# A change to a kernel

A Trainium2 kernel in raw Bass. Each change is traced through the code before it is run; then its result is given, and at the end why.

## The inputs

From the reference program:

~~~python
D_MODEL = 1024
BATCH = 1
SEQ = 256
DEPTH = 1
MEM_LEN = 256
HEAD_DIM = 64
N_HEADS = D_MODEL // HEAD_DIM
N_KV_GROUPS = 4
HEADS_PER_GROUP = N_HEADS // N_KV_GROUPS
CMP_BLOCK = 32
CMP_STRIDE = 16
SEL_BLOCK = 64
SEL_TOP_N = 16
WINDOW = 512
Q_BLOCK = 128
SEL_Q_CHUNK = 16
CONV_CH = D_MODEL
CONV_WIDTH = 31
X_HEADS = 4
X_HEAD_DIM = D_MODEL // X_HEADS
D_FF = int(math.ceil(8 * D_MODEL / 3 / 256)) * 256
REL_BUCKETS = 32
REL_MAX_DIST = 128
EPS = 1e-6
SPLIT_SIZES = (
    2 * CONV_CH,
    N_HEADS * HEAD_DIM,
    N_KV_GROUPS * HEAD_DIM,
    N_KV_GROUPS * HEAD_DIM,
    N_KV_GROUPS * HEAD_DIM,
    N_KV_GROUPS * HEAD_DIM,
    N_KV_GROUPS * HEAD_DIM,
    N_KV_GROUPS * HEAD_DIM,
    3 * N_HEADS,
    D_MODEL,
    D_MODEL,
)
N_IN = sum(SPLIT_SIZES)
SPLIT_POINTS = tuple(int(v) for v in np.cumsum(SPLIT_SIZES)[:-1])
D_MIX = D_MODEL
D_A = D_MIX // 2
D_B = D_MIX - D_A
A_GROUPS = 8
A_GROUP_DIM = D_A // A_GROUPS
CHUNK = 128
B_HEADS = 8
N_KEYS = 128
def setup_inputs(seed=0):
    out = dict(first_inputs(seed))
    for name, value in second_inputs(seed + 1).items():
        if name != "x":
            out[name + "_2"] = value
    return out
def setup_inputs(seed=0):
    import zlib
    import numpy as np
    out = dict(_drawn_inputs(seed))
    spreads = {}
    factors = {'norm_mix_g': 3.104,
     'conv_ln_g': 2.726,
     'norm_x_g': 6.649,
     'ln_v_g_2': 10.55,
     'ln_v_b_2': 9.861,
     'b_spatial_2': 10.412,
     'out_norm_a_g_2': 10.774,
     'out_norm_b_g_2': 10.305,
     'norm2_g_2': 9.936,
     'final_norm_g_2': 8.178,
     'conv_dw_b': 3.234,
     'conv_ln_b': 4.726,
     'norm_ffn_g': 4.305}
    for name, (base, spread) in spreads.items():
        noise = np.random.default_rng([zlib.crc32(name.encode()), seed]).standard_normal(out[name].shape)
        drawn = base * np.exp(spread * noise) if base else spread * noise
        out[name] = __import__('jax').numpy.asarray(drawn.astype(out[name].dtype))
    for name, factor in factors.items():
        out[name] = (out[name] * factor).astype(out[name].dtype)
    return out
~~~

## The kernel

This version passes the check below. Parts that the changes do not touch are left out, as marked.

~~~python
from contextlib import ExitStack
import math
import numpy as np
import concourse.bass as bass
from concourse import mybir
F32 = mybir.dt.float32
F32R = mybir.dt.float32r
BF16 = mybir.dt.bfloat16
U32 = mybir.dt.uint32
ALU = mybir.AluOpType
ACT = mybir.ActivationFunctionType
AX = mybir.AxisListType.X
P = 128
S = 256
TT = S // P
D = 1024
KC = D // P
# ... lines 18 to 25 left out
NCMP = (S - CMP_BLOCK) // CMP_STRIDE + 1
# ... lines 27 to 46 left out
def build(nc, stream, xT_d, memT_d, cols_d, dw_d, onehot_d, relb_d, pos_d, w1_d, w2_d, ident_d, iota_d,
          lnv_d, rope_d, wsT_d, bs_d, lc_d, skT_d, fg_d, out_d):
    ctx = ExitStack()
    with ctx:
        def sb(name, shape, dt=F32):
            return ctx.enter_context(nc.sbuf_tensor(name, shape, dt))
        def sem(name):
            return ctx.enter_context(nc.semaphore(name))
        raw = sb("ring_raw", [P, RING, D])
        w_hi = sb("ring_hi", [P, RING, D], F32R)
        w_lo = sb("ring_lo", [P, RING, D], F32R)
# ... lines 58 to 71 left out
        sums = sb("row_sum", [P, 2, 6])
        rinv = sb("row_scale", [P, 2, 6])
# ... lines 74 to 97 left out
        vx = at(25600, TT, D)
# ... lines 99 to 112 left out
        whole = [at(10240, D), at(26624, D)]
# ... lines 114 to 158 left out
        fin = at(0, TT, D)
        fsq = at(2048, TT, D)
        fg = hot[:].rearrange("p q t i -> p (q t i)")
        bank = [ctx.enter_context(nc.psum_tensor(f"bank{b}", [P, 512], F32)) for b in range(8)]
# ... lines 163 to 208 left out
        y_split = sem("y_split")
        wout_bank = sem("wout_bank")
        conv_var = sem("conv_var")
        conv_squares = sem("conv_squares")
        conv_ln = sem("conv_ln")
        conv_act = sem("conv_act")
        y_ready = sem("y_ready")
        xs = sem("xs")
        xs_max = sem("xs_max")
        xs_rinv = sem("xs_rinv")
        xs_scaled = sem("xs_scaled")
        xpt = sem("xpt")
        xo_done = sem("xo_done")
        xo_ready = sem("xo_ready")
        xo_bank = sem("xo_bank")
        hid_hi = sem("hid_hi")
        hid_ready = sem("hid_ready")
        stat_ready = sem("stat_ready")
        stat_std = sem("stat_std")
        ln2 = sem("ln2")
        mixed = sem("mixed")
        roped = sem("roped")
        qk_t = sem("qk_t")
        s2 = sem("s2")
        s2_exp = sem("s2_exp")
        p2t = sem("p2t")
        o2 = sem("o2")
        mix_ready = sem("mix_ready")
        mix_t = sem("mix_t")
        mix_split = sem("mix_split")
        wout2_bank = sem("wout2_bank")
        ffn_bank = sem("ffn_bank")
        sk_s = sem("sk_s")
        routed = sem("routed")
        route_t = sem("route_t")
        c_exp = sem("c_exp")
        c_sub = sem("c_sub")
        steps_built = sem("steps_built")
        tile_act = sem("tile_act")
        hot_built = sem("hot_built")
        hot_ready = sem("hot_ready")
        wall_ps = sem("wall_ps")
# ... lines 251 to 257 stand in the diff
        (O_MEM, O_MIX, O_XV, O_CONV, O_Y, O_X, O_XO, O_FFN, O_2, O_MIX2, O_PEER, O_EXP) = range(12)
        WHOLE = [U["gattn"] + n for n in range(2, 16, 2)]
        FIRST_USE = [U[n] for n in ("xk", "uconv", "xv", "pwout", "pwout", "xq", "xo", "ffn", "va", "wout2", "wq2", "expert_u")]
        FROM_PSUM = (O_Y, O_XO, O_MIX2)
        READY = [KC * (k + 1 - sum(f < k for f in FROM_PSUM)) for k in range(12)]
        (N_MIX, N_X, N_FFN, N_2, N_PEER) = range(5)
        SUMMED = (N_MIX, N_X, N_PEER)
        SQUARED = [1 + KC * (k - 1) for k in range(6)]
        RELEASED = {O_MIX: 0, O_XV: KC - 1, O_EXP: 2 * (KC - 1)}
        uses, filled, base = [0] * 8, {}, {}
        def pwout_unit(kind, n):
            return U["pwout"] + PWOUT.index((kind, n))
        def emptied(eng, name):
            b, n = filled[name]
            eng.wait_ge(bank_free[b], n)
        block = ctx.enter_context(nc.Block())
        @block.sync
        def _(sp):
            def load(u, slot, guarded):
                if guarded:
                    sp.wait_ge(lo_ready, u - RING + 1)
                src = stream[u] if isinstance(u, int) else stream[bass.ds(u, 1)].rearrange("a p n -> p (a n)")
                sp.dma_start(raw[:, slot, :], src).then_inc(landed[slot], 16)
            for half in range(2):
                c = slice(half * KC // 2, (half + 1) * KC // 2)
                sp.dma_start(hf[:, c, :], memT_d[:, c, :]).then_inc(mem_in[half], 16)
                load(half, half, False)
            for u in range(2, RING):
                load(u, u, False)
            body = (UNITS - RING) // RING
            with sp.Fori(0, body) as i:
                for s in range(RING):
                    load(i * RING + (RING + s), s, True)
            for u in range(RING * (body + 1), UNITS):
                load(u, u % RING, True)
# ... lines 293 to 299 stand in the diff
        def _(pe):
            def take(b, name=None):
                if uses[b]:
                    pe.wait_ge(bank_free[b], uses[b])
                uses[b] += 1
                if name is not None:
                    filled[name] = (b, uses[b])
            def drained(*banks):
                for b in banks:
                    pe.wait_ge(bank_free[b], uses[b])
            def unit(u):
                pe.wait_ge(lo_ready, u + 1)
            def three(out, wh, wl, xh, xl, start, stop, **kw):
                pe.matmul(out, wh, xh, start=start, stop=False, **kw)
                pe.matmul(out, wh, xl, start=False, stop=False, **kw)
                return pe.matmul(out, wl, xh, start=False, stop=stop, **kw)
            def chunk_ready(k, c):
                pe.wait_ge(opnd_ready, READY[k] - KC + c + 1)
            def project_whole(u, b, name):
                unit(u)
                take(b, name)
                for c in range(KC):
                    m = pe.matmul(bank[b][:, 0:S], whole[u // 2 % 2][:, c * P:(c + 1) * P], hf[:, c, :], start=c == 0, stop=c == KC - 1)
                m.then_inc(unit_done, 1)
            def project_cols(u, b, name=None, first=None, last=False):
                s = u % RING
                if u:
                    unit(u)
                else:
                    pe.wait_ge(first_half_lo, 1)
                take(b, name)
                for c in range(KC):
                    c0 = slice(c * P, (c + 1) * P)
                    if u == 0 and c == KC // 2:
                        unit(u)
                    if first is not None:
                        chunk_ready(first, c)
                    m = three(bank[b][:, 0:S], w_hi[:, s, c0], w_lo[:, s, c0], a_hi[:, c, :], a_lo[:, c, :],
                              c == 0, c == KC - 1)
                    if last and c < KC - 1:
                        m.then_inc(opnd_used, 1)
                m.then_inc(unit_done, 1)
            def chunk_of(u, b, c):
                c0 = slice(c * P, (c + 1) * P)
# ... lines 344 to 361 left out
            def row_unit(u0, j, b, first=None):
                s = (u0 + j) % RING
                unit(u0 + j)
                for k in range(2):
# ... lines 366 to 368 left out
                    n0 = slice(k * 512, (k + 1) * 512)
                    for t in range(TT):
                        t0 = slice(t * P, (t + 1) * P)
                        o = bank[b + t][:, :]
                        pe.matmul(o, a_hi[:, c, t0], w_hi[:, s, n0], start=c == 0, stop=False)
                        pe.matmul(o, a_hi[:, c, t0], w_lo[:, s, n0], start=False, stop=False)
                        m = pe.matmul(o, a_lo[:, c, t0], w_hi[:, s, n0], start=False, stop=c == KC - 1)
                m.then_inc(unit_done, 1)
            def row_unit_high_first(u, b, k):
                s = u % RING
                unit(u)
                def products(c, x, ws, start):
                    n0 = slice(c * 512, (c + 1) * 512)
                    for t in range(TT):
                        for i, w in enumerate(ws):
                            m = pe.matmul(bank[b + t][:, :], x[:, c, t * P:(t + 1) * P], w[:, s, n0], start=start and i == 0, stop=False)
# ... lines 385 to 461 left out
            def head(hh):
                c, s = hh // 2, hh % 2
                return c, slice(s * HD, (s + 1) * HD), 2 * (c // 4) + s, c // 4
            def nsa_scores(pair):
# ... lines 466 to 468 left out
                for b, kT in enumerate((ksT, kwT)):
                    for q0, n in ((slice(0, P), slice(0, P)), (slice(P, S), slice(P, 3 * P))):
# ... lines 471 to 491 left out
            def nsa_values(pair):
# ... lines 493 to 498 left out
                for b in range(2):
                    for kt in range(2):
                        for hh in both:
                            c, r, g, gp = head(hh)
                            v0 = slice(b * 256 + g * HD, b * 256 + (g + 1) * HD)
                            n = (slice(0, S), slice(S, S + P))[kt]
# ... lines 505 to 528 left out
            def gate_half(n, half):
# ... lines 530 to 533 left out
                for c in range(half * KC // 2, (half + 1) * KC // 2):
                    c0 = slice(c * P, (c + 1) * P)
# ... lines 536 to 566 left out
            def rows_out(u, n, xh, xl, name, landed_bank):
# ... lines 568 to 571 left out
                for c in range(KC):
                    c0 = slice(c * P, (c + 1) * P)
# ... lines 574 to 648 left out
            def ffn_up(u, slot, b, free):
# ... lines 650 to 652 left out
                for c in range(KC):
                    c0 = slice(c * P, (c + 1) * P)
# ... lines 655 to 657 left out
            def ffn_down(u, slot, f, par, first=False, last=False):
                pe.wait_ge(lo_ready, u + 1)
                pe.wait_ge(hid_ready, f + 1)
                for c in range(KC):
                    c0 = slice(c * P, (c + 1) * P)
# ... lines 663 to 727 left out
            def scores2(pair):
                for h in (2 * pair, 2 * pair + 1):
                    take(4 + h % 2, ("s2", h))
                for t in range(TT):
                    for h in (2 * pair, 2 * pair + 1):
                        r = slice((h % 2) * HD2, (h % 2 + 1) * HD2)
# ... lines 734 to 747 left out
            def values2(h):
# ... lines 749 to 755 left out
                for t in range(TT):
                    o = slice(t * S + n * HD2, t * S + (n + 1) * HD2)
# ... lines 758 to 837 left out
            def expert_up(u, slot, b, free):
                pe.wait_ge(lo_ready, u + 1)
                pe.wait_ge(bank_free[b], free)
                for c in range(KC):
                    c0 = slice(c * P, (c + 1) * P)
# ... lines 843 to 885 left out
            def down_half(slot, par, t, half, last=False):
                t0 = slice(t * P, (t + 1) * P)
                n0 = slice(half * 512, (half + 1) * 512)
                o = bank[2 * t + half][:, :]
                pe.matmul(o, h_hi[:, par, t0], w_hi[:, slot, n0], start=False, stop=False, skip_group_check=True)
                pe.matmul(o, h_hi[:, par, t0], w_lo[:, slot, n0], start=False, stop=False, skip_group_check=True)
                return pe.matmul(o, h_lo[:, par, t0], w_hi[:, slot, n0], start=False, stop=last, skip_group_check=True)
# ... lines 893 to 899 left out
            def last_two(u, n):
                for t in range(TT):
                    for half in range(2):
# ... lines 903 to 907 left out
                        m.then_inc(fin_bank, 1)
# ... lines 909 to 916 left out
        def _(pool):
# ... lines 918 to 924 left out
            pool.memset(ones[:], 1.0 / D).then_inc(init, 1)
# ... lines 926 to 944 left out
            for kv, (name, src) in enumerate((("kc", kcT), ("vc", vcT))):
                for j in range(2):
                    emptied(pool, (name, j))
                for odd in range(2):
                    r = slice(odd * HD, (odd + 1) * HD)
# ... lines 950 to 955 left out
            for hh in range(NH):
                s = hh % 2
                if s and hh < NH - 1:
                    pool.wait_ge(scale_ready, hh + 1)
                    pool.wait_ge(exped, hh + 1)
                    for b in range(3):
                        for t in range(TT):
                            n0, n1 = [(0, P), (P, 384)][t] if b < 2 else (t * NCMP, (t + 1) * NCMP)
                            v = prob[:, s, 384 * b + n0:384 * b + n1]
                            ins = pool.tensor_scalar(v, v, rinv[:, s, 2 * b + t:2 * b + t + 1], 1.0, ALU.mult, ALU.mult)
# ... lines 966 to 983 left out
            for h in range(XH):
                pool.wait_ge(xs_rinv, h + 1)
                emptied(pool, ("xs", h))
                for t in range(TT):
                    v = xprob[:, h % 2, t * S:(t + 1) * S]
                    ins = pool.tensor_scalar(v, v, rinv[:, h % 2, t:t + 1], 1.0, ALU.mult, ALU.mult)
# ... lines 990 to 1000 left out
            for n in range(BLOCKS):
# ... lines 1002 to 1004 left out
                for j in range(TB):
                    token = slice(n * TB + j, n * TB + j + 1)
# ... lines 1007 to 1009 left out
            pool.dma_start(fg, fg_d.to_broadcast([P, D])).then_inc(fg_in, 16)
        @block.scalar
        def _(act):
            rounded, seq = [0], [0]
            def hi(u, slot):
# ... lines 1015 to 1018 left out
                act.activation(dst, raw[:, slot, :], ACT.Copy).then_inc(hi_ready, 1)
# ... lines 1020 to 1023 left out
            def after(ins):
                ins.then_inc(act_seq, 1)
                seq[0] += 1
                act.wait_ge(act_seq, seq[0])
# ... lines 1028 to 1030 left out
            def copy_cols(name, n, dst, scale=1.0, func=ACT.Copy):
                from_unit(U[name] + n)
                b, _ = filled[(name, n)]
                act.activation(dst, bank[b][:, 0:S], func, scale=scale).then_inc(bank_free[b], 1)
            def copy_rows(name, first, dst, scale=1.0, func=ACT.Copy):
                from_unit(first + 3)
                for t in range(TT):
                    b, _ = filled[(name, t)]
                    act.activation(dst[t], bank[b][:, :], func, scale=scale).then_inc(bank_free[b], 1)
# ... lines 1040 to 1044 left out
            def squares(c):
                act.activation(sq[:, c, :], xT[:, c, :], ACT.Square).then_inc(norm_sq, 1)
# ... lines 1047 to 1051 left out
            def operand(k, source, ready):
                hi_to(FIRST_USE[k] + RING - 2)
                for c in range(KC):
# ... lines 1055 to 1059 left out
                    act.activation(a_hi[:, c, :], source(c), ACT.Copy).then_inc(opnd_hi, 1)
# ... lines 1061 to 1066 left out
            for half in range(2):
                act.wait_ge(mem_in[half], 16)
                for c in range(half * KC // 2, (half + 1) * KC // 2):
                    act.activation(a_hi[:, c, :], hf[:, c, :], ACT.Copy).then_inc(opnd_hi, 1)
                if half == 0:
                    act.wait_ge(landed[0], 16)
                    act.activation(w_hi[:, 0, 0:D // 2], raw[:, 0, 0:D // 2], ACT.Copy).then_inc(first_half_hi, 1)
                    act.activation(w_hi[:, 0, D // 2:D], raw[:, 0, D // 2:D], ACT.Copy).then_inc(hi_ready, 1)
# ... lines 1075 to 1077 left out
            for j in range(8):
# ... lines 1079 to 1081 left out
                if j == 1:
                    act.wait_ge(x_in, 16)
                    act.activation(sq, xT, ACT.Square).then_inc(norm_sq, 1)
                if j == 2:
                    act.wait_ge(brow_done, 1)
                    act.activation(brow[0:NH, S:2 * S], bank[2][0:NH, 0:S], ACT.Copy, scale=-1.0).then_inc(bank_free[2], 1)
# ... lines 1088 to 1092 left out
            def first_tap(c):
                act.activation(cacc[:, c, :], vconv[:, c, 0:S], ACT.Identity, bias=cols[:, CONV_B, c:c + 1], scale=dw[:, c, 0:1])\
# ... lines 1095 to 1110 left out
            for j in range(8):
                copy_cols("q", j, qT[:, j, :], scale=-HD ** -0.5)
# ... lines 1113 to 1116 left out
            for kv in range(2):
                act.wait_ge(cmp_h, kv + 1)
                r = slice(kv * HD, (kv + 1) * HD)
                after(act.activation(posterm[r, kv:kv + 1], bank[kv][r, G * NCMP:G * NCMP + 1], ACT.Copy))
# ... lines 1121 to 1123 left out
            for odd in range(2):
                r = slice(odd * HD, (odd + 1) * HD)
                k4 = bank[2][r, 0:G * NCMP].rearrange("p (a o n) -> p a o n", a=2, o=2)[:, :, odd, :]
                ins = act.activation(kcmp[r, :].rearrange("p (a n) -> p a n", a=2), k4, ACT.Copy)
            ins.then_inc(bank_free[2], 1)
            act.wait_ge(cmp_o, 2)
            act.activation(vcmp[0:NCMP], bank[3][0:NCMP, 0:2 * P].rearrange("p (a b) -> p a b", a=2), ACT.Copy)\
               .then_inc(bank_free[3], 1)
            def nsa_exp(hh, parts=range(6)):
# ... lines 1133 to 1135 left out
                for k in parts:
                    b, t = k // TT, k % TT
                    n0, n1 = [(0, P), (P, 384)][t] if b < 2 else (t * NCMP, (t + 1) * NCMP)
                    v = prob[:, s, 384 * b + n0:384 * b + n1]
                    ins = act.activation(v, v, ACT.Exp, bias=mx[:, s, k:k + 1], scale=-1.0, accum_out=sums[:, s, k:k + 1])
# ... lines 1141 to 1149 left out
            for t in range(TT):
                ins = act.activation(gates[:, :, :, t], bank[b][:, t * S:t * S + 3 * NH].rearrange("p (b h) -> p b h", b=3), ACT.Copy)
# ... lines 1152 to 1155 left out
            def gate_copy(n, b=7):
                act.wait_ge(unit_done, U["gattn"] + n + 1)
                dst = gatt[:, n, :] if n < KC else gcon[:, n - KC, :]
                act.activation(dst, bank[b][:, 0:S], ACT.Copy).then_inc(bank_free[b], 1)
            def probs_out(hh):
# ... lines 1161 to 1164 left out
                for b in range(2):
                    act.activation(pT[:, s, b, :], bank[4 + b][:, :], ACT.Copy).then_inc(bank_free[4 + b], 1)
            def nsa_out(pair):
                act.wait_ge(attended, 2 * pair + 2)
                b, _ = filled[("o", pair)]
                act.activation(qT[:, pair, :], bank[b][:, 0:S], ACT.Copy).then_inc(bank_free[b], 1)
# ... lines 1171 to 1192 left out
            for c in range(KC):
                act.wait_ge(conv_cent, c + 1)
                act.activation(hf[:, c, :], cacc[:, c, :], ACT.Square).then_inc(conv_sq, 1)
# ... lines 1196 to 1203 left out
            for j in range(4):
# ... lines 1205 to 1207 left out
                for c in (2 * j, 2 * j + 1):
                    act.wait_ge(conv_act, c + 1)
                    act.activation(a_hi[:, c, :], sq[:, c, :], ACT.Copy).then_inc(opnd_hi, 1)
            copy_rows("xv1", U["xv"] + 4, [vx[:, t, 512:1024] for t in range(TT)])
            for i, (kind, n) in enumerate(PWOUT):
                hi_to(U["pwout"] + i + RING)
                if kind == 1 and n + 2 < KC or i == 1 or i == 2:
# ... lines 1215 to 1218 left out
                    act.activation(h_hi[:, k % 2, :], hf[:, k, :], ACT.Copy).then_inc(opnd_hi, 1)
            def tail_operand(name, k, gain, released):
                act.wait_ge(unit_done, FIRST_USE[k] - 1)
                for c in range(KC):
# ... lines 1223 to 1225 left out
                    act.activation(a_hi[:, c, :], xT[:, c, :], ACT.Copy, scale=cols[:, gain, c:c + 1]).then_inc(opnd_hi, 1)
# ... lines 1227 to 1229 left out
            def x_exp(h):
# ... lines 1231 to 1234 left out
                for t in range(TT):
                    ins = act.activation(xprob[:, s, t * S:(t + 1) * S], bank[6][:, t * S:(t + 1) * S], ACT.Exp,
                                         bias=mx[:, s, t:t + 1], scale=-1.0, accum_out=sums[:, s, t:t + 1])
                ins.then_inc(bank_free[6], 1)
            def x_copy(h):
# ... lines 1240 to 1242 left out
                act.activation(xpT[:, h % 2, :], bank[7][:, :], ACT.Copy).then_inc(bank_free[7], 1)
            def x_hi(h):
                for k in range(2):
# ... lines 1246 to 1248 left out
                    act.activation(dst[:, c, :], bank[(4 if h else 2) + k][:, 0:S], ACT.Copy).then_inc(opnd_hi, 1)
# ... lines 1250 to 1280 left out
            def ffn_hi(par, f):
                act.wait_ge(ffn_prod, f + 1)
                act.activation(h_hi[:, par, :], act2[:, par, :], ACT.Copy).then_inc(hid_hi, 1)
            n0 = base["ffn"]
# ... lines 1285 to 1288 left out
            ffn_silu(0, n0[0] + 1)
            hi(u0 + RING, (u0 + RING) % RING)
            ffn_hi(0, 0)
            with act.Fori(0, 5) as i:
                for k in range(4):
                    u, par = u0 + 2 + 3 * k, (k + 1) % 2
                    hi(i * 12 + (u + 3), (u + 3) % RING)
                    ffn_silu(par, i * 2 + (n0[2 * par] + 1 + (k + 1) // 2))
# ... lines 1297 to 1303 left out
            ffn_silu(1, n0[2] + 1 + f // 2)
# ... lines 1305 to 1311 left out
            act.activation(std[0:2, :], bank[b][0:2, 0:S], ACT.Copy).then_inc(bank_free[b], 1)
# ... lines 1313 to 1319 left out
            act.activation(std[:], bank[7][:, 0:S], ACT.Sqrt, bias=eps[:, 0:1], scale=float(D)).then_inc(bank_free[7], 1)
            act.wait_ge(col_std, 4)
            def copy_scaled(name, dst, col, func=ACT.Copy):
                from_unit(U[name] + 3)
                for t in range(TT):
                    b, _ = filled[(name, t)]
                    act.activation(dst[:, t, :], bank[b][:, :], func, scale=col[:, t:t + 1]).then_inc(bank_free[b], 1)
# ... lines 1327 to 1332 left out
            def rotated_copies(n):
                for half in range(2):
                    act.wait_ge(qk_t, 2 * n + half + 1)
                    act.activation(qk2T[:, n, 2 * half:2 * half + 2, :].rearrange("p a b -> p (a b)"), bank[6 + half][:, :],
                                   ACT.Copy).then_inc(bank_free[6 + half], 1)
# ... lines 1338 to 1340 left out
            def exp2(h):
                s = h % 2
                emptied(act, ("s2", h))
                for t in range(TT):
                    v = prob2[:, s, t * S:(t + 1) * S]
                    ins = act.activation(v, v, ACT.Exp, bias=mx[:, s, t:t + 1], scale=-1.0, accum_out=sums[:, s, t:t + 1])
                ins.then_inc(s2_exp, 1)
            def probs_copy(h):
                b = 6 + h % 2
                act.wait_ge(p2t, h + 1)
                act.activation(pT2[:, h, :], bank[b][:, :], ACT.Copy).then_inc(bank_free[b], 1)
            def mix_hi(half):
                for c in range(4):
                    k = 4 * half + c
                    act.wait_ge(mix_t, 2 * half + c // 2 + 1)
                    act.activation(a_hi[:, k, :], bank[6 + c // 2][:, (c % 2) * S:(c % 2 + 1) * S], ACT.Copy,
                                   scale=cols[:, G_OUT2, k:k + 1]).then_inc(opnd_hi, 1)
# ... lines 1358 to 1367 left out
            act.activation(v2[:, 0, :], bank[b][:, :], ACT.Copy, scale=pcol[:, 0:1]).then_inc(bank_free[b], 1)
# ... lines 1369 to 1379 left out
            rcol = sums[:, 1, 0:TT]
            def subkey_copy(hp):
                act.wait_ge(sk_s, hp + 1)
                b, _ = filled[("sk", hp)]
                act.activation(sc[:, :, hp, :], bank[b][:, 0:S].rearrange("p (t k) -> p t k", t=TT), ACT.Copy)\
                   .then_inc(bank_free[b], 1)
            for j in range(2 * PH):
# ... lines 1387 to 1391 left out
                if j == 9:
                    act.wait_ge(col_sum, 2)
                    act.activation(rcol, bank[7][:, 0:S:P], ACT.Copy).then_inc(bank_free[7], 1)
# ... lines 1395 to 1410 left out
            for t in range(TT):
                act.activation(pick[:, 2, t, :], pick[:, 2, t, :], ACT.Exp, scale=rcol[:, t:t + 1]).then_inc(c_exp, 1)
# ... lines 1413 to 1415 left out
            for t in range(TT):
                act.wait_ge(route_t, t + 1)
                act.activation(routeT[:, :, t * P:(t + 1) * P], bank[6 + t][:, 0:384].rearrange("p (a b) -> p a b", a=3), ACT.Copy)\
                   .then_inc(bank_free[6 + t], 1)
            for k in range(RING):
                early_gelu(EARLY // RING - 1, k)
            for q in range(2):
                emptied(act, ("route", q))
            u0 = U["expert_u"] + EARLY
            def hidden_hi(n, par):
                act.activation(h_hi[:, par, :], wall[:, bass.ds(n, 1), :].rearrange("p a t -> p (a t)"), ACT.Copy)\
                   .then_inc(ehid_hi, 1)
            for n in range(BLOCKS):
                q = n % 2
                gated = TB * (n + 1)
                hi(u0 + n + 3, (u0 + n + 3) % RING)
                if n == BLOCKS - 1:
                    for b in range(2):
                        act.wait_ge(bank_free[6 + b], base["late"][2 + b])
                    hidden_hi(0, 0)
                act.wait_ge(unit_done, u0 + n + 1)
                if gated < S:
                    act.activation(wall[:, EARLY + n, gated:S], bank[4 + q][:, gated:S], ACT.Gelu_apprx_tanh)
                act.activation(bank[4 + q][:, 0:gated], bank[4 + q][:, 0:gated], ACT.Gelu_apprx_tanh).then_inc(tile_act, 1)
            u0 = U["expert_v"]
            def down(i, k):
                n = i * RING + k
                act.wait_ge(unit_done, n + u0)
                hidden_hi(n + 1, (k + 1) % 2)
                hi(n + (u0 + 3), (u0 + k + 3) % RING)
            with act.Fori(0, BLOCKS // RING - 1) as i:
                for k in range(RING):
                    down(i, k)
            for k in range(RING):
                if k == RING - 1:
                    for q in range(2):
                        act.wait_ge(bank_free[4 + q], base["late"][q])
                down(BLOCKS // RING - 1, k)
            with act.Fori(BLOCKS // RING, NEXP // RING - 1) as i:
                for k in range(RING):
                    down(i, k)
            for n in range(NEXP - RING, NEXP - 1):
                act.wait_ge(unit_done, u0 + n)
                hidden_hi(n + 1, (n + 1) % 2)
                hi_end = u0 + n + 3
# ... lines 1461 to 1479 stand in the diff
            def lo(u, slot):
                dve.wait_ge(hi_ready, u + 1)
                n = 1 if isinstance(u, int) and u in WHOLE else D
                dve.tensor_tensor(w_lo[:, slot, 0:n], raw[:, slot, 0:n], (raw if n == 1 else w_hi)[:, slot, 0:n].bitcast(F32), ALU.subtract)\
                   .then_inc(lo_ready, 1)
            def lo_to(n):
                for u in range(split_done[0], min(n, UNITS)):
                    lo(u, u % RING)
                split_done[0] = max(split_done[0], n)
            def after(ins):
                ins.then_inc(dve_seq, 1)
                seq[0] += 1
                dve.wait_ge(dve_seq, seq[0])
            def from_unit(u):
                lo_to(u + RING)
                dve.wait_ge(unit_done, u + 1)
            def add_chunks(v):
                after(dve.tensor_tensor(v[:, 0:4, :], v[:, 0:4, :], v[:, 4:8, :], ALU.add))
                after(dve.tensor_tensor(v[:, 0:2, :], v[:, 0:2, :], v[:, 2:4, :], ALU.add))
                return dve.tensor_tensor(v[:, 0, :], v[:, 0, :], v[:, 1, :], ALU.add)
            def add_squares(k):
                dve.wait_ge(norm_sq, SQUARED[k] + KC if k else 1)
                add_chunks(sq).then_inc(squares_added, 1)
            def rstd(b_name):
                emptied(dve, b_name)
                after(dve.reciprocal(std[:], std[:]))
            def normed(n, gain, dst):
                rstd(("norm", n))
                gained(gain, dst)
            def gained(gain, dst):
                for c in range(KC):
                    dve.scalar_tensor_tensor(dst[:, c, :], xT[:, c, :], cols[:, gain, c:c + 1], std[:], ALU.mult, ALU.mult)\
                       .then_inc(norm_out, 1)
            def operand_rest(k, source, chunks=range(KC)):
                if k != O_MIX:
                    lo_to(FIRST_USE[k] + RING - 2)
                for c in chunks:
                    dve.wait_ge(opnd_hi, KC * k + c + 1)
                    dve.tensor_tensor(a_lo[:, c, :], source(c), a_hi[:, c, :].bitcast(F32), ALU.subtract)\
                       .then_inc(opnd_ready, 1)
                if KC - 1 in chunks:
                    lo_to(FIRST_USE[k] + RING - 1)
# ... lines 1522 to 1528 left out
            for half in range(2):
# ... lines 1530 to 1532 left out
                if half == 0:
                    dve.wait_ge(first_half_hi, 1)
                    dve.tensor_tensor(w_lo[:, 0, 0:D // 2], raw[:, 0, 0:D // 2], w_hi[:, 0, 0:D // 2].bitcast(F32), ALU.subtract)\
                       .then_inc(first_half_lo, 1)
                    dve.wait_ge(hi_ready, 1)
                    dve.tensor_tensor(w_lo[:, 0, D // 2:D], raw[:, 0, D // 2:D], w_hi[:, 0, D // 2:D].bitcast(F32), ALU.subtract)\
# ... lines 1539 to 1546 left out
            dve.tensor_tensor(cols[:, G_BOTH, :], cols[:, G_FINAL, :], cols[:, G_NORM1, :], ALU.mult)
            dve.memset(mean2[:, :, 0], 1.0 / D)
            dve.scalar_tensor_tensor(mean2[:, :, 1], cols[:, G_FINAL, :], 1.0 / D, cols[:, G_FINAL, :], ALU.mult, ALU.mult)
# ... lines 1550 to 1557 left out
            def glu(j):
# ... lines 1559 to 1561 left out
                dve.tensor_tensor(vconv[:, j, CONV_W - 1:], bank[b][:, 0:S], act2[:, j % 2, :], ALU.mult)\
                   .then_inc(bank_free[b], 1)
                emptied(dve, ("uconv", 2 * j))
            def tap(n):
# ... lines 1566 to 1571 left out
                dve.scalar_tensor_tensor(cacc[:, c, :], vconv[:, c, k:k + S], dw[:, c, k:k + 1], cacc[:, c, :], ALU.mult, ALU.add)\
# ... lines 1573 to 1585 left out
            def nsa_bias(hh):
# ... lines 1587 to 1593 left out
                for b in (1, 0):
                    for t in range(TT):
                        n0, n1 = ((0, P), (P, 384))[t]
                        ins = with_bias(prob[:, s, 384 * b + n0:384 * b + n1], bank[2 * s + b][:, n0:n1],
# ... lines 1598 to 1606 left out
            def nsa_scale(hh):
                s = hh % 2
                dve.wait_ge(exped, hh + 1)
                r3, s3 = (v[:, s, :].rearrange("p (b t) -> p b t", b=3) for v in (rinv, sums))
                after(dve.scalar_tensor_tensor(r3, s3, 1e-30, gates[:, :, hh, :], ALU.max, ALU.mult))
                dve.reciprocal(rinv[:, s, :], rinv[:, s, :]).then_inc(scale_ready, 1)
            def nsa_weigh(hh):
                s = hh % 2
                dve.wait_ge(scale_ready, hh + 1)
                for b in range(3):
                    for t in range(TT):
                        n0, n1 = [(0, P), (P, 384)][t] if b < 2 else (t * NCMP, (t + 1) * NCMP)
                        v = prob[:, s, 384 * b + n0:384 * b + n1]
                        ins = dve.tensor_scalar(v, v, rinv[:, s, 2 * b + t:2 * b + t + 1], 1.0, ALU.mult, ALU.mult)
# ... lines 1621 to 1630 left out
            after(dve.reciprocal(gates, gates))
# ... lines 1632 to 1673 left out
            for c in range(KC):
                dve.scalar_tensor_tensor(hf[:, c, :], cacc[:, c, :], cols[:, CONV_LNG, c:c + 1], std[:], ALU.mult, ALU.mult)\
# ... lines 1676 to 1679 left out
            dve.tensor_tensor(qT, qT, gatt, ALU.mult)
# ... lines 1681 to 1686 left out
            def mixed_chunk(j):
# ... lines 1688 to 1691 left out
                dve.tensor_tensor(cacc[:, j, :], bank[b][:, 0:S], gcon[:, j, :], ALU.mult).then_inc(bank_free[b], 1)
# ... lines 1693 to 1714 left out
            def rest_bank(name, b, k, gain):
                emptied(dve, (name, b))
                for c in (2 * b, 2 * b + 1):
                    dve.wait_ge(opnd_hi, KC * k + c + 1)
                    dve.scalar_tensor_tensor(a_lo[:, c, :], xT[:, c, :], cols[:, gain, c:c + 1], a_hi[:, c, :].bitcast(F32),
                                             ALU.mult, ALU.subtract).then_inc(opnd_ready, 1)
# ... lines 1721 to 1736 left out
            def x_evict(j):
                from_unit(U["xq"] + j)
                b, _ = filled[("xq", j)]
                dve.scalar_tensor_tensor(qT[:, j, :], bank[b][:, 0:S], -XHD ** -0.5, std[:], ALU.mult, ALU.mult)\
# ... lines 1741 to 1745 left out
            def x_inverse(h):
# ... lines 1747 to 1749 left out
                dve.reciprocal(rinv[:, h % 2, 0:TT], sums[:, h % 2, 0:TT]).then_inc(xs_rinv, 1)
# ... lines 1751 to 1786 left out
            u0, n0 = U["ffn"], base["ffn"]
            def ffn_pre(u, par):
                dve.wait_ge(unit_done, u + 1)
                dve.tensor_tensor(act2[:, par, :], bank[4 + 2 * par][:, 0:S], std[:], ALU.mult)\
                   .then_inc(bank_free[4 + 2 * par], 1)
            def ffn_gate(u, par, f, n):
                dve.wait_ge(unit_done, u + 2)
                dve.tensor_tensor(gate[:, par, :], bank[5 + 2 * par][:, 0:S], std[:], ALU.mult)\
# ... lines 1795 to 1797 left out
                dve.tensor_tensor(act2[:, par, :], gate[:, par, :], act2[:, par, :], ALU.mult).then_inc(ffn_prod, 1)
# ... lines 1799 to 1805 left out
            ffn_gate(u0, 0, 0, n0[1] + 1)
            lo(u0 + RING, (u0 + RING) % RING)
            hidden_rest(0, hid_hi, hid_ready, 1)
            with dve.Fori(0, 5) as i:
                for k in range(4):
# ... lines 1811 to 1814 left out
                    ffn_gate(i * 12 + u, par, i * 4 + (k + 1), i * 2 + (n0[1 + 2 * par] + 1 + (k + 1) // 2))
# ... lines 1816 to 1822 left out
            ffn_gate(u, 1, f, n0[3] + 1 + f // 2)
# ... lines 1824 to 1829 left out
            after(dve.tensor_scalar(pcol, bank[6][:, 0:2 * TT:2], EPS, EPS * EPS, ALU.mult, ALU.add))
# ... lines 1831 to 1835 left out
            dve.reciprocal(pcol, pcol).then_inc(col_std, 1)
            dve.wait_ge(col_std, 3)
            dve.tensor_scalar(pcolq, pcol, -HD2 ** -0.5, None, ALU.mult).then_inc(col_std, 1)
# ... lines 1839 to 1848 left out
            after(dve.reciprocal(var, var))
            for t in range(TT):
                if t:
                    lo_to(U["q2"] + 3 + RING)
                after(dve.tensor_scalar(va[:, t, :], va[:, t, :], stat[:, 2 * t:2 * t + 1], stat[:, 2 * t + 1:2 * t + 2],
                                        ALU.subtract, ALU.mult))
                after(dve.tensor_tensor(va[:, t, :], va[:, t, :], lnv[:, 0, :], ALU.mult))
                dve.tensor_tensor(va[:, t, :], va[:, t, :], lnv[:, 1, :], ALU.add).then_inc(ln2, 1)
            dve.wait_ge(const2_in, 96)
            def rotate(name, rows, t):
# ... lines 1859 to 1863 left out
                for k, dst in enumerate((tmpA, tmpB)):
                    ins = dve.tensor_tensor(dst[:, t, :].rearrange("p (a b) -> p a b", b=32), x3,
                                            rope[:, t, k, :].unsqueeze(1).to_broadcast([P, 16, 32]), ALU.mult)
# ... lines 1867 to 1889 left out
            def inverse_sums(h):
                dve.wait_ge(s2_exp, h + 1)
                after(dve.reciprocal(rinv8[:, h, :], sums[:, h % 2, 0:TT]))
            def values_scaled(four):
                b = 4 + four
                dve.wait_ge(o2, four + 1)
                for t in range(TT):
                    ins = dve.tensor_tensor(mix[:, 1, t, four * S:(four + 1) * S].rearrange("p (h d) -> p h d", d=HD2),
                                            bank[b][:, t * S:(t + 1) * S].rearrange("p (h d) -> p h d", d=HD2),
                                            rinv8[:, 4 * four:4 * four + 4, t].unsqueeze(2).to_broadcast([P, 4, HD2]), ALU.mult)
                ins.then_inc(bank_free[b], 1)
                emptied(dve, ("o2", four))
            def spatial_gate(t):
                emptied(dve, ("ua", t))
                dve.wait_ge(mixed, t + 1)
                for g in range(8):
                    g0 = slice(g * 64, (g + 1) * 64)
                    ins = dve.scalar_tensor_tensor(mix[:, 0, t, g0], bank[t][:, g0], bs[:, g:g + 1], ua[:, t, g0],
                                                   ALU.add, ALU.mult)
                ins.then_inc(bank_free[t], 1)
                emptied(dve, ("mixed", t))
            def mix_squares(half):
                for t in range(TT):
                    n = 4 + 2 * half + t
                    after(dve.tensor_tensor_reduce(tmpA[:, t, :], mix[:, half, t, :], mix[:, half, t, :], 1.0 / 512, 0.0, ALU.mult,
                                                   ALU.add, stat[:, n:n + 1]))
                dve.tensor_copy(stat[:, 20 + half:21 + half], stat[:, 5 + 2 * half:6 + 2 * half]).then_inc(stat_ready, 1)
            def mix_scaled(half):
                dve.wait_ge(stat_std, 2 + half)
                after(dve.reciprocal(stat[:, 4 + 2 * half:6 + 2 * half], stat[:, 4 + 2 * half:6 + 2 * half]))
                for t in range(TT):
                    dve.tensor_scalar(mix[:, half, t, :], mix[:, half, t, :], stat[:, 4 + 2 * half + t:5 + 2 * half + t], None, ALU.mult)\
                       .then_inc(mix_ready, 1)
            def mix_lo(half):
                for c in range(4):
                    k = 4 * half + c
                    dve.wait_ge(opnd_hi, KC * O_MIX2 + (k // 2 + 1) * 2)
                    dve.scalar_tensor_tensor(a_lo[:, k, :], bank[6 + c // 2][:, (c % 2) * S:(c % 2 + 1) * S], cols[:, G_OUT2, k:k + 1],
                                             a_hi[:, k, :].bitcast(F32), ALU.mult, ALU.subtract).then_inc(mix_split, 1)
# ... lines 1929 to 1932 left out
            for j in range(4):
# ... lines 1934 to 1936 left out
                if j == 3:
                    dve.wait_ge(unit_done, U["v2"] + 4)
                    b, _ = filled[("v2", 1)]
                    dve.tensor_scalar(v2[:, 1, :], bank[b][:, :], pcol[:, 1:2], None, ALU.mult).then_inc(bank_free[b], 1)
# ... lines 1941 to 1943 left out
                for c in (2 * j, 2 * j + 1):
                    dve.scalar_tensor_tensor(xT[:, c, :], xT[:, c, :], cols[:, G_FINAL, c:c + 1], std[:], ALU.mult, ALU.mult)
# ... lines 1946 to 1984 left out
            for t in range(TT):
                for a0, a1, n0, nb in ((0, LOW, 0, TOPK), (LOW, TOPK, LOW * TOPK, SHORT)):
                    rows = cand[:, t * PH:(t + 1) * PH, n0:n0 + (a1 - a0) * nb].rearrange("p h (a b) -> p h a b", b=nb)
# ... lines 1988 to 2002 left out
            after(dve.tensor_scalar(least, high, float(SHORT), float(LOW * (TOPK - SHORT)), ALU.mult, ALU.add))
            after(dve.scalar_tensor_tensor(least, high, float(TOPK), least, ALU.mult, ALU.min))
# ... lines 2005 to 2009 left out
            def lookups(t):
# ... lines 2011 to 2014 left out
                after(dve.tensor_tensor(prod.rearrange("p k j (a h) -> p (k j) a h", h=PH), eq.rearrange("p k j (a h) -> p (k j) a h", h=PH),
                                        idxb[:, t, :, :, :].rearrange("p k j h -> p (k j) h").unsqueeze(2).to_broadcast([P, 2 * TOPK, TOPK, PH]),
                                        ALU.mult))
# ... lines 2018 to 2035 left out
            after(dve.reciprocal(psm, psm))
            for t in range(TT):
                w3 = pick[:, 2, t, :].rearrange("p (h k) -> p h k", k=TOPK)
                ins = dve.tensor_tensor(w3, w3, psm[:, t * PH:(t + 1) * PH].unsqueeze(2).to_broadcast([P, PH, TOPK]), ALU.mult)
# ... lines 2040 to 2043 left out
            def build_hots(n):
# ... lines 2045 to 2047 left out
                for j in range(TB):
                    token = slice(n * TB + j, n * TB + j + 1)
                    ins = dve.tensor_scalar(row_hot[q][j], iota_k[:], routeT[:, 0, token], routeT[:, 2, token], ALU.is_equal, ALU.mult)
                ins.then_inc(hot_ready, 1)
            def gate_block(n):
                q, done, tokens = n % 2, EARLY + n, slice(n * TB, (n + 1) * TB)
                dve.wait_ge(wall_ps, n + 1)
                w = bank[6 + q][:, :].rearrange("p (t i) -> p i t", t=TB)
                v = wall[:, 0:done, tokens]
                dve.tensor_tensor(v, w[:, 0:done, :], v, ALU.mult)
                dve.tensor_copy(wall[:, done:NEXP, tokens], w[:, done:NEXP, :]).then_inc(bank_free[6 + q], 1)
            def gate_tile(n):
                q = n % 2
                dve.wait_ge(tile_act, n + 1)
                dve.wait_ge(bank_free[6 + q], base["blocks"][q] + n // 2 + 1)
                v = wall[:, EARLY + n, 0:TB * (n + 1)]
                dve.tensor_tensor(v, bank[4 + q][:, 0:TB * (n + 1)], v, ALU.mult).then_inc(bank_free[4 + q], 1)
            def hidden_lo(n, par):
                dve.wait_ge(ehid_hi, n + 1)
                dve.tensor_tensor(h_lo[:, par, :], wall[:, bass.ds(n, 1), :].rearrange("p a t -> p (a t)"),
                                  h_hi[:, par, :].bitcast(F32), ALU.subtract).then_inc(ehid_ready, 1)
            build_hots(0)
            lo_to(U["expert_u"] + EARLY + RING - 1)
            for q in range(2):
                dve.wait_ge(bank_free[4 + q], base["early"][q])
            u0 = U["expert_u"] + EARLY
            for n in range(BLOCKS):
                if n + 1 < BLOCKS:
                    build_hots(n + 1)
                gate_block(n)
                lo(u0 + n + 3, (u0 + n + 3) % RING)
                if n == BLOCKS - 1:
                    for q in range(2):
                        dve.wait_ge(bank_free[6 + q], base["late"][2 + q])
                    hidden_lo(0, 0)
                gate_tile(n)
            u0 = U["expert_v"]
            for q in range(2):
                dve.wait_ge(bank_free[4 + q], base["late"][q])
            with dve.Fori(0, NEXP // RING - 1) as i:
                for k in range(RING):
                    hidden_lo(i * RING + (k + 1), (k + 1) % 2)
                    lo(i * RING + (u0 + k + 3), (u0 + k + 3) % RING)
            for n in range(NEXP - RING, NEXP - 1):
                hidden_lo(n + 1, (n + 1) % 2)
# ... lines 2093 to 2107 stand in the diff
def r_units(w):
    return w.reshape(4, 2, P, 512).transpose(0, 2, 1, 3).reshape(4, P, D)
def chunks(v):
    return np.ascontiguousarray(v.reshape(KC, P, -1).transpose(1, 0, 2))
def distance_buckets():
    n = np.arange(S)
    nf = np.maximum(n, 1).astype(np.float32)
    large = 16 + (np.log(nf / np.float32(16)) / np.float32(math.log(8)) * np.float32(16)).astype(np.int32)
    return np.where(n < 16, n, np.minimum(large, 31))
def kernel(**inputs):
    import concourse.bacc as bacc
    from concourse.bass_utils import run_bass_kernel_spmd
    a = {k: np.asarray(v) for k, v in inputs.items()}
    heads = [(2 * gp + g) * R + r for gp in range(2) for r in range(R) for g in range(2)]
    feats = np.concatenate([np.arange(h * HD, (h + 1) * HD) for h in heads])
    w = a["w_in"][0]
    cut = np.cumsum([2 * D, NH * HD] + [G * HD] * 6 + [3 * NH, D, D])
    wu, wq, wkc, wvc, wks, wvs, wkw, wvw, wg, wgc, wga = np.split(w, cut[:-1], axis=1)
    glu = np.stack([wu[:, :D].reshape(D, KC, P), wu[:, D:].reshape(D, KC, P)], axis=2).reshape(D, 2 * D)
    wg = wg.reshape(D, 3, NH)[:, [1, 2, 0]][:, :, heads].reshape(D, 3 * NH)
    gates = np.concatenate([wg, np.zeros((D, P - 3 * NH), np.float32)], axis=1)
    xkv, fin, fout = a["xkv_w"][0], a["ffn_in_w"][0], a["ffn_out_w"][0]
    F = FC * P
    fa, fb, fd = c_units(fin[:, :F]), c_units(fin[:, F:]), fout.reshape(FC, P, D)
    ffn = [fa[0], fb[0]]
    for f in range(1, FC):
        ffn += [fa[f], fb[f], fd[f - 1]]
    ffn.append(fd[FC - 1])
    pw, wout = c_units(a["conv_pw_w"][0][:, feats]), a["w_out"][0][feats].reshape(KC, P, D)
    w2i = a["w_in_2"][0]
    eu = a["expert_u_2"][0].reshape(NEXP, P, KC, P).transpose(0, 3, 2, 1).reshape(NEXP, P, D)
    ev = a["expert_v_2"][0].reshape(NEXP, P, D)
    stream = np.concatenate([
        c_units(xkv[:, :D]), c_units(glu), c_units(wkc), c_units(wvc),
        c_units(wq[:, feats]), c_units(wks), c_units(wkw), c_units(gates),
        r_units(np.concatenate([wvs, wvw], axis=1)), c_units(wga[:, feats]), c_units(wgc[:, feats]),
        r_units(xkv[:, D:D + 512]), r_units(xkv[:, D + 512:]),
        np.stack([(pw, wout)[kind][n] for kind, n in PWOUT]), c_units(a["xq_w"][0]), a["xo_w"][0].reshape(KC, P, D),
        np.stack(ffn)] + [r_units(w2i[:, 512 * n:512 * (n + 1)]) for n in (1, 2, 3, 0, 4)] + [
        a["w_out_2"][0].reshape(KC, P, D), c_units(a["w_query_2"][0]), eu, ev])
    cols = np.stack([chunks(v)[:, :, 0] for v in (
        a["norm_mix_g"][0], a["norm_x_g"][0], a["norm_ffn_g"][0], a["final_norm_g"], a["norm1_g_2"][0], a["norm2_g_2"][0],
# ... lines 2150 to 2160 left out
    host = {
# ... lines 2162 to 2167 left out
        "skT": a["sub_keys_2"][0].transpose(2, 0, 1), "fg": a["final_norm_g_2"][None, :],
# ... lines 2169 to 2174 left out
    out = nc.dram_tensor("out_rows", (S, D), F32, kind="ExternalOutput").ap()
    build(nc, *args, out)
    r = run_bass_kernel_spmd(nc, [arrays], core_ids=[0])
    return r.results[0]["out_rows"].reshape(1, S, D)
~~~

## The check

Each version is built for the chip and then run in the instruction-level simulator with its race detector on. The run must end, and the outputs must be finite and agree with the reference within bounds. A version can fail by a data race, a semaphore race, a deadlock, NaN or inf, wrong values, a read of memory that it has not written, or a refusal by the build. The simulator fills memory that was never written with NaN and refuses most reads of bytes that still belong to an earlier tile. The race detector takes semaphore waits and drains, with what follows from them, as order. Queue order serves between TensorE's matmuls and transposes, except in the row-tile case below; on another engine it does not order a compute instruction's write after an earlier compute instruction's read, whatever the distance. It also counts as data races, when nothing orders them, two engines on one PSUM bank and 32-partition quadrant, reads included; two matmuls from different row tiles of one tiling mode into one bank and quadrant; and two Pool instructions in which different Q7 cores both read or both write the same 16 partitions, the cores being counted from each operand's start partition. A wait on an engine's compute instruction covers its earlier compute instructions. Most reads of SBUF or PSUM bytes last written under another tensor's name are refused, padding included.

## Change 1, to the kernel above

~~~diff
--- before.py
+++ after.py
@@ -251,7 +251,9 @@
         ehid_hi = sem("ehid_hi")
         ehid_ready = sem("ehid_ready")
         fin_bank, fin_sq = sem("fin_bank"), sem("fin_sq")
-        fin_out = sem("fin_out")
+        fin_out = [sem("fin_by_dve"), sem("fin_by_act")]
+        fin_gained = sem("fin_gained")
+        fin_scale = sem("fin_scale")
         fg_in = sem("fg_in")
         stored = sem("stored")
         U = FIRST
@@ -293,7 +295,7 @@
             for t in range(TT):
                 for half in range(2):
                     n0 = slice(half * 512, (half + 1) * 512)
-                    sp.wait_ge(fin_out, 2 * t + half + 1)
+                    sp.wait_ge(fin_out[half], t + 1)
                     sp.dma_start(out_d[t * P:(t + 1) * P, n0], fin[:, t, n0]).then_inc(stored, 16)
             sp.wait_ge(stored, 32 * TT)
         @block.tensor
@@ -1461,19 +1463,25 @@
                 if hi_end < UNITS:
                     hi(hi_end, hi_end % RING)
             after(act.activation(rinv[:, 1, 0:1], eps[:, 0:1], ACT.Sqrt))
-            def fin_squares(t):
-                for half in range(2):
-                    act.wait_ge(fin_bank, 2 * t + half + 1)
-                    ins = act.activation(fsq[:, t, half * 512:(half + 1) * 512], bank[2 * t + half][:, :], ACT.Square,
-                                         accum_out=sums[:, t, half:half + 1])
-                ins.then_inc(fin_sq, 1)
+            def fin_squares(t, half):
+                act.wait_ge(fin_bank, 2 * t + half + 1)
+                act.activation(fsq[:, t, half * 512:(half + 1) * 512], bank[2 * t + half][:, :], ACT.Square,
+                               accum_out=sums[:, t, half:half + 1]).then_inc(fin_sq, 1)
+            def fin_half(t):
+                act.wait_ge(fin_scale, t + 1)
+                act.wait_ge(fin_gained, 2 * t + 2)
+                act.activation(fin[:, t, 512:D], fin[:, t, 512:D], ACT.Copy, scale=rinv[:, 0, t:t + 1]).then_inc(fin_out[1], 1)
             def fin_std(t):
                 act.wait_ge(stat_ready, TT + 3 + t)
                 act.activation(rinv[:, 0, t:t + 1], rinv[:, 0, t:t + 1], ACT.Sqrt, bias=eps[:, 0:1], scale=1.0 / D).then_inc(stat_std, 1)
-            fin_squares(0)
+            fin_squares(0, 0)
+            fin_squares(0, 1)
             fin_std(0)
-            fin_squares(1)
+            fin_squares(1, 0)
+            fin_half(0)
+            fin_squares(1, 1)
             fin_std(1)
+            fin_half(1)
         @block.vector
         def _(dve):
             split_done, seq = [0], [0]
@@ -2093,15 +2101,23 @@
                 if u0 + n + 3 < UNITS:
                     lo(u0 + n + 3, (u0 + n + 3) % RING)
             dve.wait_ge(fg_in, 16)
+            def fin_gain(t, half):
+                n0 = slice(half * 512, (half + 1) * 512)
+                dve.wait_ge(fin_bank, 2 * t + half + 1)
+                dve.tensor_tensor(fin[:, t, n0], bank[2 * t + half][:, :], fg[:, n0], ALU.mult).then_inc(fin_gained, 1)
+            fin_gain(0, 0)
+            fin_gain(0, 1)
             for t in range(TT):
-                dve.wait_ge(fin_sq, t + 1)
+                dve.wait_ge(fin_sq, 2 * t + 2)
                 dve.tensor_tensor(rinv[:, 0, t:t + 1], sums[:, t, 0:1], sums[:, t, 1:2], ALU.add).then_inc(stat_ready, 1)
                 dve.wait_ge(stat_std, 4 + t)
-                after(dve.reciprocal(rinv[:, 0, t:t + 1], rinv[:, 0, t:t + 1]))
-                for half in range(2):
-                    n0 = slice(half * 512, (half + 1) * 512)
-                    dve.scalar_tensor_tensor(fin[:, t, n0], bank[2 * t + half][:, :], rinv[:, 0, t:t + 1], fg[:, n0], ALU.mult, ALU.mult)\
-                       .then_inc(fin_out, 1)
+                dve.reciprocal(rinv[:, 0, t:t + 1], rinv[:, 0, t:t + 1]).then_inc(fin_scale, 1)
+                dve.wait_ge(fin_scale, t + 1)
+                dve.wait_ge(fin_gained, 2 * t + 1)
+                dve.tensor_scalar(fin[:, t, 0:512], fin[:, t, 0:512], rinv[:, 0, t:t + 1], None, ALU.mult).then_inc(fin_out[0], 1)
+                if t == 0:
+                    fin_gain(1, 0)
+                    fin_gain(1, 1)
 def c_units(w):
     k, n = w.shape
     return w.reshape(KC, P, n // P, P).transpose(2, 1, 0, 3).reshape(n // P, P, D)
~~~

### Trace

1. The hunks, in order.
- Hunk 1: `fin_out` becomes a list of two semaphores (`fin_by_dve`, `fin_by_act`); `fin_gained` and `fin_scale` are new.
- Hunk 2: the Sync store of `fin[:, t, n0]` waits on `fin_out[half] >= t + 1`.
- Hunk 3 (ScalarE): `fin_squares(t, half)` reads `bank[2t+half]`, writes `fsq` and `sums[:, t, half]`, and increments `fin_sq` once per half. New `fin_half(t)` scales `fin[:, t, 512:D]` in place by `rinv[:, 0, t]`. New order: squares (0,0), (0,1), std 0, squares (1,0), half 0, squares (1,1), std 1, half 1.
- Hunk 4 (VectorE): new `fin_gain(t, half)` reads `bank[2t+half]` and `fg`, writes `fin[:, t, n0]`, waits on `fin_bank`, increments `fin_gained`. The `fin_sq` wait becomes `2t+2`. The reciprocal increments `fin_scale` in place of `after`. VectorE scales only `fin[:, t, 0:512]`.

2. Semaphores and stores. Three more semaphores; the full list is left out, so no total can be formed. `fin_out[0]` is raised only by VectorE's `tensor_scalar`, once per t. `fin_out[1]` is raised only by `fin_half`, once per t. The waits are 1, 1, 2, 2, each met by one producer. `stored` gets 4 × 16 = 64 = `32 * TT`. The counts agree.

3. Operands. `fin_gain` has one PSUM tensor input (`bank`, fp32) and one SBUF input (`fg`), with an SBUF output. The Trainium skill, page "PSUM — Partial Sum Buffer", allows VectorE at most one tensor input from PSUM, which holds here. `fin_half` uses Copy with a `[P,1]` pointer scale on SBUF, the form of `copy_scaled`; source and destination are 128 × 512 fp32. `tensor_scalar` has identical input and output ranges, not a partial overlap. No refusal follows from the printed lines.

4. Progress, run by hand. `fin_bank` counts 1 to 4 from `m.then_inc(fin_bank, 1)` in `last_two`.
- VectorE: `fin_gain(0,0)` needs `fin_bank` 1, `fin_gain(0,1)` needs 2; `fin_gained` reaches 2.
- ScalarE: squares (0,0) and (0,1) need `fin_bank` 1 and 2; `fin_sq` reaches 2.
- VectorE t=0: `fin_sq >= 2` is met, the add raises `stat_ready`. ScalarE `fin_std(0)` waits for `TT + 3 + 0 = 5`, unchanged, and raises `stat_std` to 4. The reciprocal raises `fin_scale` to 1; `fin_gained >= 1` is met; `fin_out[0]` reaches 1.
- VectorE `fin_gain(1,0)`, `(1,1)` need `fin_bank` 3 and 4; `fin_gained` reaches 4.
- ScalarE squares (1,0), then `fin_half(0)` needs `fin_scale` 1 and `fin_gained` 2, both supplied without ScalarE work later than `fin_std(0)`. Squares (1,1) bring `fin_sq` to 4.
- VectorE t=1: `fin_sq >= 4`, `stat_ready` 6, `stat_std` 5, `fin_scale` 2, `fin_gained >= 3`, `fin_out[0]` 2. `fin_half(1)` needs `fin_scale` 2 and `fin_gained` 4.
Every wait is reachable and no cycle forms.

5. Bank 0. In the old code VectorE's read of `bank[2t+half]` stood behind `dve.wait_ge(fin_sq, t + 1)`, so ScalarE's squares on both banks of tile t had completed. Is the moved read still behind that wait? The new lines:
- ScalarE: `act.wait_ge(fin_bank, 2 * t + half + 1)`, then `act.activation(fsq[...], bank[2 * t + half][:, :], ACT.Square, ...)`.
- VectorE: `dve.wait_ge(fin_bank, 2 * t + half + 1)`, then `dve.tensor_tensor(fin[:, t, n0], bank[2 * t + half][:, :], fg[:, n0], ALU.mult)`.
For (0,0) both are released by `fin_bank >= 1` and both read all 128 partitions and 512 columns of bank 0. Before `fin_gain(0,0)` VectorE waits on `fg_in`, `ehid_hi` and `hi_ready`; these are raised by instructions earlier than `fin_squares(0,0)`. The first `fin_sq` wait comes after both gains. In the other direction, ScalarE's first wait on `fin_gained` is in `fin_half(0)`, after squares (0,0) and (0,1). Neither read is ordered against the other. The same PSUM page states that two engines on one bank and quadrant collide, a ScalarE read with a VectorE read included, and the check counts this pair as a data race.

6. Banks 1 to 3.
- Bank 1: squares (0,1) and `fin_gain(0,1)` both hang on `fin_bank >= 2` alone; unordered in the same way.
- Bank 2: before `fin_gain(1,0)` VectorE has seen `stat_std >= 4`, which covers ScalarE up to `fin_std(0)`; squares (1,0) come after that. ScalarE has seen `stat_ready` 5 only, earlier than the gain. A third conflict.
- Bank 3: squares (1,1) follow `fin_half(0)`, whose `fin_gained >= 2` covers only tile 0's gains. VectorE waits for `fin_sq >= 4` only after `fin_gain(1,1)`. A fourth conflict.

7. The earlier write into `fin`. `fin = at(0, TT, D)` aliases a shared arena. The write of tile 0 now follows `fin_bank >= 1` rather than a ScalarE wait. What else is placed on those bytes stands in lines left out, so this cannot be settled. `fsq = at(2048, TT, D)` begins where the 2 × 1024 elements of `fin` end, if `at` counts elements.

8. `fin` read after write. VectorE's `tensor_scalar` on `fin[:, t, 0:512]` follows `dve.wait_ge(fin_gained, 2 * t + 1)`: count 1 is gain (0,0), count 3 is gain (1,0). `fin_half(t)` waits for `2t+2`: gains (0,1) and (1,1). Each wait names the writer of the range read.

9. `rinv` and `sums`. The reciprocal's result reaches both engines through `fin_scale >= t + 1`, which replaces the removed `after`. `fin_half(0)` reads `rinv[:, 0, 0]`; the t=1 add writes `rinv[:, 0, 1]`, a different element. `sums[:, 0, 0:2]` is complete at `fin_sq` 2 and `sums[:, 1, 0:2]` at 4, as waited. These close.

10. Values. The result is (bank × fg) × rinv in place of (bank × rinv) × fg, a rounding-level difference in fp32; `fg` is read behind `dve.wait_ge(fg_in, 16)`.

11. Weighing. Counts, progress, operands and arithmetic hold. The reads of banks 0 to 3 by ScalarE and VectorE have no semaphore path between them on any schedule, so the detector should flag them whatever the timing. The first met is bank 0: `fin_squares(0, 0)` against `fin_gain(0, 0)`. The open point of step 7 would be of the same class or nearby, and is only possible. The forecast is a data race by PSUM bank conflict.

Verdict before the run: it fails with a data race (chance of passing: 3 in 100).

### Result

The version failed with a data race.

~~~text
PsumBankConflict: PSUM bank conflict (core 0): Activation READ(bank0) and the earlier DVE READ(bank0) both use PSUM bank 0, partitions 0-31, and nothing orders them: the earlier instruction is DVE instruction #2255 and engine Activation is only synchronized with DVE instructions through #2254.
Prior Instruction I-11930 : DVE TensorTensor wait:S[fin_bank]>=1 out=[dt.float32@arena_set:[[32768, 128], [1, 512]]] in=[dt.float32@bank0_set:[[512, 128], [1, 512]], dt.float32@onehots_set:[[1024, 128], [1, 512]]] op=AluOpType.mult  update:S[fin_gained]++1
Current Instruction I-8523 : ACT Activation wait:S[fin_bank]>=1 out=[dt.float32@arena_set+2048:[[32768, 128], [1, 512]], dt.float32@row_sum_set:[[12, 128], [1, 1]]] in=[dt.float32@bank0_set:[[512, 128], [1, 512]], 0, 1, 0] func=ActivationFunctionType.Square  update:S[fin_sq]++1
~~~

## Trying a fix

Step 5 found this fault: DVE instruction #2255 (I-11930) is `fin_gain(0, 0)` and Activation I-8523 is `fin_squares(0, 0)`, both released by `fin_bank` >= 1 on bank 0. Step 6 adds banks 1 to 3. Each gain needs its own half's `fin_sq` count.

~~~diff
--- before.py
+++ after.py
@@ -2104,5 +2104,5 @@
             def fin_gain(t, half):
                 n0 = slice(half * 512, (half + 1) * 512)
-                dve.wait_ge(fin_bank, 2 * t + half + 1)
+                dve.wait_ge(fin_sq, 2 * t + half + 1)
                 dve.tensor_tensor(fin[:, t, n0], bank[2 * t + half][:, :], fg[:, n0], ALU.mult).then_inc(fin_gained, 1)
             fin_gain(0, 0)
~~~

`fin_sq` counts 1 to 4 name squares (0,0), (0,1), (1,0), (1,1), so each gain follows its bank's square and, through it, `fin_bank`. Count 3 precedes `fin_half(0)`; count 4 follows it and needs only tile 0's gains and `fin_scale` 1, so no cycle forms. The open risk is an unseen user of the arena bytes of `fin`, now written earlier than in the passing kernel. It looks small. Chance of passing: 92 in 100.

The patched version passed the check.

The run confirms that `fin_sq` waits 1 to 4 order the bank reads and leave no deadlock; the patched version was not run on a chip. The patch cures the fault and keeps the change, giving up any overlap of a gain with its own bank's square. A wait for `fin_gained >= 2 * t + half + 1` in `fin_squares`, with the gains left behind `fin_bank`, could order each pair instead (not run). The forecast's "needs only tile 0's gains and `fin_scale` 1" is false: squares (1,1) also wait for `fin_bank >= 4`.

## Why change 1 failed

The deciding rule comes from the Trainium skill, page "PSUM — Partial Sum Buffer": two engines on one bank and 32-partition quadrant collide, a ScalarE read with a VectorE read included. By that page a chip is harmed too whenever the reads overlap: it raises `PSUM_COLLISION` and colliding readers mostly get wrong data (not run). Before the change, `dve.wait_ge(fin_sq, t + 1)` put both squares of tile t ahead of VectorE's reads.

The trace in hindsight. Steps 5 and 6 decided it, and both hold. The conflicts of step 6 on banks 1 to 3 are not reported, since the message gives one pair; the patched version's `fin_sq` waits 2, 3 and 4 cover those banks. The message shows `arena_set+2048` for `fsq`, which fits step 7's reading of `at`. Step 7's doubt about other users of `fin` rested on left-out lines; it was not the reported fault, and the patched version moves that write behind `fin_sq`. Steps 2 and 4 also leaned on left-out lines: the semaphore total, the `fin_bank` count, the earlier `stat_ready` increments.

To carry over. When a change moves one engine's access to a PSUM bank, list every access by another engine, read or write, to the same bank and 32-partition quadrant, and find the wait that orders the two. A shared wait on the producer orders neither reader against the other.
